# A change to a kernel

A Trainium2 kernel in raw Bass. Each change is traced through the code before it is run; then its result is given, and at the end why.

## The inputs

From the reference program:

~~~python
D_MODEL = 1024
BATCH = 1
SEQ = 1024
DEPTH = 1
DEC_BATCH = 8
DEC_SEQ = 16
PAST_LEN = 512
CHUNK = 64
HEAD_DIM = 64
N_HEADS = D_MODEL // HEAD_DIM
H_B = (5 * N_HEADS) // 16
H_C = (5 * N_HEADS) // 16
H_A = N_HEADS - H_B - H_C
D_MIX = N_HEADS * HEAD_DIM
D_IN = 3 * D_MIX + H_A
BAND_CHUNKS = 8
BAND = BAND_CHUNKS * CHUNK
REL_CLIP = 128
N_REL = 2 * REL_CLIP + 1
Q_BLOCK = 128
N_GROUPS = 4
EXPERTS_PER_GROUP = 4
N_EXPERTS = N_GROUPS * EXPERTS_PER_GROUP
TOP_K = 2
D_EXPERT = D_MODEL // 4
D_PLE = 256
FORGET_BIAS = 2.0
EPS = 1e-6
ATTN_SCALE = HEAD_DIM ** -0.5
NEG_INF = -1e30
kernel_name = 'streaming_hybrid_fox_band_stickbreak_hmoe'
~~~

The reference program's inputs, by name, type and shape:

~~~text
x_prompt: float32 [1, 1024, 1024]
x_sample: float32 [8, 16, 1024]
p_prompt: float32 [1, 1, 1024, 256]
p_sample: float32 [1, 8, 16, 256]
cache_a_k: float32 [1, 8, 512, 6, 64]
cache_a_v: float32 [1, 8, 512, 6, 64]
cache_a_logf: float32 [1, 8, 512, 6]
cache_b_k: float32 [1, 8, 512, 5, 64]
cache_b_v: float32 [1, 8, 512, 5, 64]
cache_c_k: float32 [1, 8, 512, 5, 64]
cache_c_v: float32 [1, 8, 512, 5, 64]
norm_mix: float32 [1, 1024]
w_in: float32 [1, 1024, 3078]
b_f: float32 [1, 6]
g_qa: float32 [1, 64]
g_ka: float32 [1, 64]
g_qb: float32 [1, 64]
g_kb: float32 [1, 64]
rel_bias: float32 [1, 5, 257]
g_mix_out: float32 [1, 1024]
w_out: float32 [1, 1024, 1024]
norm_ffn: float32 [1, 1024]
w_router_group: float32 [1, 1024, 4]
b_router_group: float32 [1, 4]
w_router_expert: float32 [1, 1024, 16]
b_router_expert: float32 [1, 16]
w_exp_gate: float32 [1, 16, 1024, 256]
w_exp_up: float32 [1, 16, 1024, 256]
w_exp_down: float32 [1, 16, 256, 1024]
w_ple: float32 [1, 256, 1024]
norm_ple: float32 [1, 1024]
w_ple_gate: float32 [1, 1024, 1024]
~~~

## The kernel

This version passes the check below. Parts that the changes do not touch are left out, as marked.

~~~python
from contextlib import ExitStack
import concourse.bass as bass
from concourse import mybir
F32 = mybir.dt.float32
F32R = mybir.dt.float32r
BF16 = mybir.dt.bfloat16
ACT = mybir.ActivationFunctionType
ALU = mybir.AluOpType
AX = mybir.AxisListType
ds = bass.ds
P = 128
D = 1024
KD = D // P
SEQ = 1024
NB, TS = 8, 16
PAST = 512
TOK = SEQ + NB * TS
NT = TOK // P
QT = SEQ // P
H, HD = 16, 64
HA, HB, HC = 6, 5, 5
# ... lines 22 to 24 left out
EXT = 768
PT = PAST // P
NE, NG, EG, DE = 16, 4, 4, 256
DP = 256
ROWS = 104
BS = 2 * ROWS
BLOCKS = (2 * TOK - NE) // BS + NE
PAIRS = (BLOCKS + 1) // 2
LEAST_PAIRS = ((2 * TOK + BS - 1) // BS + 1) // 2
# ... lines 34 to 39 stand in the diff
SCALE = HD ** -0.5
def wait(e, sem, count, own=None):
# ... lines 42 to 44 left out
    if own is not None and not isinstance(count, int):
        e.sem_inc(own, 1)
class Steps:
    def __init__(self, e, sem, base, own=None):
        self.e, self.sem, self.base, self.n, self.own = e, sem, base, 0, own
    def then(self, ins):
        self.n += 1
        ins.then_inc(self.sem, 1)
        wait(self.e, self.sem, self.base + self.n, self.own)
# ... lines 54 to 83 left out
def fill_matrices(pool, c, s):
# ... lines 85 to 88 left out
        s.then(pool.affine_select(out=v, in_=v, compare_op=op, fill=fill, base=base,
                                  pattern=pattern, channel_multiplier=mult))
# ... lines 91 to 104 left out
    rows = c["block_rows"]
# ... lines 106 to 118 left out
def causal_scores(pe, c, score, qT, kT, q):
    two = range(2)
# ... lines 121 to 123 left out
    for lo in range(0, P * (q + 1), 512):
        hi = min(lo + 512, P * (q + 1))
        for e in two:
            rows = slice(HD * e, HD * e + HD)
# ... lines 128 to 130 left out
def projection(nc, c, a, dram, h, early):
    with ExitStack() as ctx:
        sb = lambda n, s, d=F32: ctx.enter_context(nc.sbuf_tensor(n, s, d))
        ps = lambda n, s: ctx.enter_context(nc.psum_tensor(n, s, F32))
        used = []
        def sem(n):
            used.append(ctx.enter_context(nc.semaphore(n)))
            return used[-1]
        two = range(2)
# ... lines 140 to 145 left out
        ZS, XS, QS = 4, 3, 4
# ... lines 147 to 153 left out
        late = h[:, 4:4 + XS, :].rearrange("p g n -> p (g n)")
        stage = [late[:, SEQ * u:SEQ * u + SEQ].rearrange("p (k n) -> p k n", k=KD) for u in range(XS)]
        biasx = late[0:HB, 0:EXT]
        cp = late[0:HA, 0:2 * SEQ].rearrange("h (i n) -> h i n", i=2)
# ... lines 158 to 177 left out
        tp = score[:, 0, :].rearrange("p (u n) -> p u n", u=2)
# ... lines 179 to 239 left out
        with nc.Block() as block:
# ... lines 241 to 409 left out
            def _(act):
# ... lines 411 to 420 left out
                def rows(n):
# ... lines 422 to 495 left out
            def _(dve):
# ... lines 497 to 515 left out
                def scale_heads(U):
# ... lines 517 to 527 left out
                    for i, (lo, hi) in enumerate(((0, na), (na, nh))):
                        if lo < hi:
                            part = row[:, HD * lo:HD * hi].rearrange("p (h d) -> p h d", d=HD)
                            ins = dve.tensor_tensor(part, part, gk[:, i, :].unsqueeze(1).to_broadcast([P, hi - lo, HD]), ALU.mult)
# ... lines 532 to 634 left out
    for half in range(2):
# ... lines 636 to 639 left out
def sample_values(pe, out, pt_new, pt_past, v, cv):
    both = v[:, QT, :].unsqueeze(1).to_broadcast([P, 2, HD])
    pe.matmul(out.rearrange("p (e d) -> p e d", d=HD), pt_new, both, start=True, stop=False, skip_group_check=True)
    for kt in range(PT):
        for j in range(NB // 2):
            rows = slice(2 * TS * j, 2 * TS * j + 2 * TS)
# ... lines 646 to 655 left out
def norm_heads(dve, row, sm, gmo, m2):
    for g, (h0, nh) in enumerate(GROUPS):
        cols = slice(HD * h0, HD * (h0 + nh))
        ins = dve.scalar_tensor_tensor(out=m2[:, cols], in0=row[:, cols], scalar=sm[:, g:g + 1], in1=gmo[:, cols],
                                       op0=ALU.mult, op1=ALU.mult)
    return ins
def heads(nc, c, a, dram, merged, released, early, late, mixw):
    name = "heads_"
    with ExitStack() as ctx:
        sb = lambda n, s, d=F32: ctx.enter_context(nc.sbuf_tensor(name + n, s, d))
        ps = lambda n, s: ctx.enter_context(nc.psum_tensor(name + n, s, F32))
        def sem(n):
            released.append(ctx.enter_context(nc.semaphore(name + n)))
            return released[-1]
        two = range(2)
# ... lines 671 to 683 left out
        spare = lambda i, n: early["ring"][:, NT * 2 * HD + P * i:NT * 2 * HD + P * (i + n)]
# ... lines 685 to 691 left out
        tp = ps("turn", [P, 2, 512])
# ... lines 693 to 698 left out
        for g, (h0, nh) in enumerate(pairs):
            if nh == 2:
                tiles = [(q, q) for q in ([0, 7, 3, 6, 2, 5, 1, 4] if band(g) else [7, 6, 5, 4, 0, 3, 1, 2] if forget(g) else [7, 0, 6, 1, 5, 2, 4, 3])]
            else:
                tiles = [(7, 0), (6, 1), (5, 2), (4, 3)]
# ... lines 704 to 758 left out
        with nc.Block() as block:
            @block.sync
            def _(sp):
                def load_tokens(g):
# ... lines 763 to 769 left out
                    else:
                        for t, src in ((qT, j), (kT, KD + j)):
                            for e in two:
                                rows = dram["qkT"][src, HD * (h0 % 2):HD * (h0 % 2) + HD, :]
# ... lines 774 to 776 left out
                    for e in range(nh):
                        if forget(g):
                            load_forget_bias(sp, dram, h0 + e, bias[u][:, e, :], bias_loaded[u])
                        elif band(g):
                            at = P * EXT * (h0 + e - HA)
                            rows = bass.AP(dram["bias"].tensor, at + P - 1, [[EXT - 1, P], [1, PAST + P]])
# ... lines 783 to 832 left out
            def _(pe):
                ident, identb = c["ident"], c["identb"]
                def scores(U):
# ... lines 836 to 846 left out
                    rows = lambda e: slice(HD * e, HD * e + HD)
# ... lines 848 to 852 left out
                    if not prompt(U):
# ... lines 854 to 859 left out
                        for e in parts(U):
                            for j in range(NB // 2):
                                some = slice(2 * TS * j, 2 * TS * j + 2 * TS)
# ... lines 863 to 869 left out
                    for i in two:
                        for e in parts(U):
                            some = keys(U, e)[4 * i:4 * i + 4]
# ... lines 873 to 894 left out
                def values(U):
# ... lines 896 to 903 left out
                    at = {b: x for x, b in enumerate(blocks[U])}
# ... lines 905 to 989 left out
            def _(dve):
# ... lines 991 to 1034 left out
                def write(U):
# ... lines 1036 to 1056 left out
                    rows = op[:, s, P:2 * P].rearrange("p (e d) -> p e d", d=HD)
# ... lines 1058 to 1064 left out
                    elif soft(U):
                        ins = dve.tensor_tensor(out(q[0]), rows, by.unsqueeze(2).to_broadcast([P, nh, HD]), ALU.mult)
# ... lines 1067 to 1069 left out
                for x in range(NU + 2):
# ... lines 1071 to 1089 left out
                    if x == NU - 2:
                        dve.wait_ge(mixw["gmo_loaded"], 16)
                        dve.wait_ge(mixw["m_scale"], 1)
                        norm_heads(dve, merged[:, 0, :], mixw["sm"][:, 0, :], mixw["gmo"], mixw["m2"]).then_inc(mixw["m_normed"], 1)
# ... lines 1094 to 1097 left out
def over_tile_steps(e, step):
# ... lines 1099 to 1102 left out
        step(2 * m + 1, 1, m)
    step(NT - 1, 0, NT // 2)
# ... lines 1105 to 1111 stand in the diff
        sem = lambda n: ctx.enter_context(nc.semaphore("mix_" + n))
        two = range(2)
        w_out, w_low, w_r, b_r, gmo, gff, gcol = (mixw[n] for n in ("w_out", "w_low", "w_r", "b_r", "gmo", "gff", "gcol"))
# ... lines 1115 to 1121 left out
        mT = [mixw["mT"]] + [pair_mT[n % 2][:, :, :] for n in range(1, NT)]
        mT_low = [mixw["mT_low"]] + [pair_low[n % 2][:, :, :] for n in range(1, NT)]
        hT = sb("hT", [P, KD, P])
# ... lines 1125 to 1131 stand in the diff
        x_loaded = [sem(f"x_loaded{u}") for u in two]
        act_chain, m_scale, m_normed, m_turned = (mixw[n] for n in ("act_chain", "m_scale", "m_normed", "m_turned"))
# ... lines 1134 to 1153 left out
        with nc.Block() as block:
            @block.sync
            def _(sp):
# ... lines 1157 to 1162 left out
                sp.dma_start(g_ple[:, :], a["norm_ple_cols"]).then_inc(gate_loaded, 16)
                for n in range(NT):
                    if n + 2 < NT:
                        load(n + 2)
# ... lines 1167 to 1172 stand in the diff
            def _(pe):
                def turn(src, dst, ready, copied, n, done):
# ... lines 1175 to 1231 left out
            def _(act):
                def scale_heads(n):
                    wait(act, m_normed, n - 1)
                    group_scale(act, c, merged[:, n, :], sq, sm[:, n % 2, :], act_chain, 6 * n)
                    act.sem_inc(m_scale, 1)
# ... lines 1237 to 1248 left out
                def copies(src, dst, turned, free, count, n, done):
                    for half in two:
                        act.wait_ge(turned, 2 * n + half + 1)
                        wait(act, free, count)
                        act.activation(dst[:, 4 * half:4 * half + 4, :].rearrange("p j n -> p (j n)"), src[:, half, :],
                                       ACT.Copy).then_inc(done, 1)
# ... lines 1255 to 1276 left out
            def _(dve):
                def norm_merged(n):
                    dve.wait_ge(m_scale, n + 1)
                    wait(dve, m_turned, 2 * n)
                    norm_heads(dve, merged[:, n, :], sm[:, n % 2, :], gmo, m2[n]).then_inc(m_normed, 1)
                def norm_rows(n):
                    dve.wait_ge(h_scale, n + 1)
                    wait(dve, x_stored[n % 2], 16 * (n // 2))
# ... lines 1285 to 1341 left out
            def _(pool):
# ... lines 1343 to 1347 left out
                pool.iota(counts_i["lane"][:, :], pattern=[[0, 1]], base=0, channel_multiplier=1).then_inc(iotas, 1)
# ... lines 1349 to 1358 left out
                pool.memset(zeros[:, :], 0.0).then_inc(zero_made, 1)
                pool.wait_ge(zero_made, 1)
                spread = zeros[:, :].unsqueeze(1).to_broadcast([ROWS, 4, D // 4])
                for j in range(4 * LEAST_PAIRS, 4 * PAIRS):
                    pool.dma_start(dram["grouped"][j * ROWS:(j + 1) * ROWS, :].rearrange("p (i n) -> p i n", i=4), spread)\
                        .then_inc(zeroed, 16)
# ... lines 1365 to 1371 stand in the diff
        sem = lambda n: ctx.enter_context(nc.semaphore("moe_" + n))
        two = range(2)
        U32 = mybir.dt.uint32
        LATE = NT - EARLY_PLE
        SB2 = 2 * SLOTBLOCKS
        FT = DE // P
# ... lines 1378 to 1383 stand in the diff
        spare = lambda lo, n: taken[:, lo:lo + n]
        t16, M1, M2 = (spare(NT * NE * i, NT * NE).rearrange("p (n g e) -> p n g e", n=NT, g=NG) for i in range(3))
        M, pos = (spare(NT * NE * i, NT * NE).rearrange("p (n e) -> p n e", n=NT) for i in (3, 4))
        cmp = spare(NT * NE * 5, NT * NE).rearrange("p (e n) -> p e n", e=NE)
        M12 = spare(NT * NE, 2 * NT * NE).rearrange("p (k n e) -> p k n e", k=2, n=NT)
# ... lines 1389 to 1391 left out
        before = sb("before", [P, NE + 1])
        first_two = sb("first_two", [P, 2, NE])
        owner_two = sb("owner_two", [P, 2])
        bown = sb("bown", [P, SLOTBLOCKS])
        half_ = sb("half", [P, 1])
        slotf, part = (sb(n, [P, 2, NT]) for n in ("slotf", "part"))
        part_i = sb("part_i", [P, 2, NT], mybir.dt.int32)
        part_b, row_b = (sb(n, [P, 2, NT], BF16) for n in ("part_b", "row_b"))
# ... lines 1400 to 1419 stand in the diff
        turned_x = sb("xT", [P, 2 * KD * BS])
        xT = [turned_x[:, KD * BS * u:KD * BS * u + KD * BS].rearrange("p (k n) -> p k n", k=KD) for u in two]
        half_words = lambda lo, n: turned_x[:, lo:lo + n // 2].bitcast(BF16)
        at_row = half_words(0, 2 * NT * ROWS).rearrange("p (k n r) -> p k n r", k=2, n=NT)
        at_part = half_words(NT * ROWS, 2 * NT * SB2).rearrange("p (k n b) -> p k n b", k=2, n=NT)
# ... lines 1425 to 1430 stand in the diff
        hid_high, hid_low = (sb(n, [P, FT * BS], F32R) for n in ("hid_high", "hid_low"))
# ... lines 1432 to 1438 stand in the diff
        hT_low = [hT_both[:, 2 * D + D * u:3 * D + D * u].rearrange("p (k n) -> p k n", k=KD) for u in two]
        wg_high = [sb(f"wg_high{i}", [P, KD, 512], F32R) for i in two]
        ssq = sb("ssq", [P, NT])
        rstd = sb("rstd", [P, NT])
# ... lines 1443 to 1449 stand in the diff
        chosen = sem("chosen")
        counted = sem("counted")
        owned = sem("owned")
        two_owned = sem("two_owned")
# ... lines 1454 to 1459 stand in the diff
        split_high = sem("split_high")
# ... lines 1461 to 1477 left out
        y_stored = sem("y_stored")
# ... lines 1479 to 1485 stand in the diff
        late_loaded = [sem(f"late_loaded{i}") for i in range(LATE)]
        pled_half = sem("pled_half")
        ple_copied = sem("ple_copied")
# ... lines 1489 to 1524 left out
        with nc.Block() as block:
            @block.sync
            def _(sp):
                def step(b, u, m, last):
                    if last != "past":
                        e = sp.value_load(owner[0:1, ds(b, 1)], min_val=0, max_val=NE - 1)
                        if isinstance(b, int) and b == 1:
                            sp.wait_ge(x_loaded, 32)
                            sp.wait_ge(late_pled, 2 * LATE)
# ... lines 1534 to 1536 left out
                        if isinstance(b, int) and b == 1:
                            for i in range(LATE):
                                sp.wait_ge(late_copied, 2 * i + 2)
                                sp.dma_start(dram["ple"][P * i:P * i + P, :], late_pq[i]).then_inc(late_stored, 16)
                    if last == "past":
                        wait(sp, upped, b - 1, own)
                        sp.dma_start(wp, a["w_ple"].rearrange("(k p) n -> p k n", p=P)).then_inc(wp_loaded, 16)
                        sp.dma_start(pT, a["pT"][0:EARLY_PLE].rearrange("i p k n -> p i k n")).then_inc(p_loaded, 16)
                    if not (isinstance(b, int) and b < 2):
                        wait(sp, y_taken, YC * (b - 1), own)
                        sp.dma_start(block_rows(b - 2), y).then_inc(y_stored, 16)
                    if last == "past":
# ... lines 1549 to 1567 stand in the diff
                    sp.dma_start(a["y"][(NT - 1) * P:NT * P, 512 * half:512 * half + 512],
                                 yo[:, (NT - 1) % 2, 512 * half:512 * half + 512]).then_inc(out_stored[(NT - 1) % 2], 16)
# ... lines 1570 to 1572 left out
            def _(pool):
                def gather(b, u):
                    second = isinstance(b, int) and b == 1
                    if isinstance(b, int) and b == 2:
                        pool.wait_ge(turned, TG)
# ... lines 1578 to 1584 stand in the diff
                        rows_of = lambda t: index[:, u, t:t + 1]
                    for t in two:
                        pool.indirect_dma_start(out=(xg_second if second else xg)[:, t, :], out_offset=None, in_=dram["x_rows"],
                                                in_offset=bass.IndirectOffsetOnAxis(ap=rows_of(t), axis=0))\
                            .then_inc(x_second_loaded if second else x_loaded, 16)
                def step(b, u, m, last):
# ... lines 1591 to 1596 left out
                    if isinstance(b, int) and b == 1:
                        pool.wait_ge(late_stored, 16 * LATE)
                    pool.dma_start(wd[u], a["w_ed"][ds(e, 1)].rearrange("a (f p) n -> p (a f) n", p=P))\
# ... lines 1600 to 1606 stand in the diff
                wait(pool, y_stored, 32 * pairs + 16, pool_turns)
                def gather_rows(n):
# ... lines 1609 to 1613 left out
                def scale(n):
# ... lines 1615 to 1617 left out
                    pool.tensor_tensor(rstd[:, n:n + 1], rstd[:, n:n + 1], counts["root"][:, :], ALU.pow).then_inc(scaled, 1)
# ... lines 1619 to 1625 left out
            def _(pe):
# ... lines 1627 to 1677 left out
                        up(u, 1, 0)
                        up(u, 1, 1).then_inc(upped, 1)
                def late(i, half):
                    wait(pe, late_copied, 2 * i + half - 3)
                    for k in range(KP):
                        mm = pe.matmul(gu[:, i % 2, half, :], pT_first[:, i, k, :], wp_first[:, k, 512 * half:512 * half + 512],
                                       start=(k == 0), stop=(k == KP - 1))
                    mm.then_inc(late_pled, 1)
                def ple(n, halves=two):
                    pe.wait_ge(p_loaded, 16)
                    for half in halves:
                        if n == 0 and half == 1:
                            pe.wait_ge(y_taken, 2 * YC * pairs)
                        wait(pe, ple_copied, 2 * n + half - 1)
# ... lines 1692 to 1705 left out
                def gate(n, half):
# ... lines 1707 to 1710 left out
                    for k in range(KD):
                        for i, (xs, ws) in enumerate(((hT, wg), (hT_low, wg_high), (hT, wg_high))):
                            mm = pe.matmul(gu[:, u, half, :], xs[u][:, k, :], ws[half][:, k, :],
                                           start=(k == 0 and i == 0), stop=(k == KD - 1 and i == 2))
                    if half == 1:
# ... lines 1716 to 1743 stand in the diff
                pe.wait_ge(wp_loaded, 16)
                pe.wait_ge(y_taken, 2 * YC * pairs - 1)
                for n in range(EARLY_PLE - 1):
                    ple(n)
# ... lines 1748 to 1757 left out
            def _(act):
                def copies(b, u):
                    for g in range(TG):
                        act.wait_ge(turned, TG * b + g + 1)
                        wait(act, upped, b - 1)
                        act.activation(xT[u][:, 2 * g:2 * g + 2, :].rearrange("p j n -> p (j n)"), tp[:, g % 2, 0:2 * BS],
                                       ACT.Copy).then_inc(copied, 1)
                def step(b, u, m, last):
                    if behind(b):
# ... lines 1767 to 1769 left out
                        act.activation(sig[:, :], gu[:, uu, 0, 0:FT * BS], ACT.Sigmoid).then_inc(opened, 1)
# ... lines 1771 to 1773 left out
                        act.activation(last_high if last == "past" else hid_high[:, :], sig[:, :], ACT.Copy).then_inc(raised, 1)
                    if last is None:
                        copies(b + 1, 1 - u)
                    if last != "past":
                        act.wait_ge(down_loaded[u], 16 * (m + 1))
                        wait(act, downed, YC * (b - 1))
                        act.activation(wd_high[u], wd[u], ACT.Copy).then_inc(down_split, 1)
# ... lines 1781 to 1787 stand in the diff
                        wait(act, gated, n - 1)
                        act.activation(hT[n % 2][:, 4 * half:4 * half + 4, :].rearrange("p j n -> p (j n)"), tp[:, half, :],
                                       ACT.Copy).then_inc(h_copied, 1)
# ... lines 1791 to 1800 left out
                def open_last():
                    n = NT - 1
                    act.wait_ge(scaled, n + 1)
                    wait(act, finished, n - 1)
                    for half in two:
# ... lines 1806 to 1811 stand in the diff
                for i in two:
# ... lines 1813 to 1828 stand in the diff
                    copy_ple(n)
                copy_ple(EARLY_PLE - 1, (0,))
                copy_rows(0)
                copy_ple(EARLY_PLE - 1, (1,))
# ... lines 1833 to 1840 left out
            def _(dve):
# ... lines 1842 to 1848 left out
                def take(b, to):
                    if to is y:
                        wait(dve, y_stored, 16 * b)
                    for t in two:
                        for half in two:
                            dve.wait_ge(downed, YC * b + 2 * t + half + 1)
                            dve.tensor_copy(to[:, t, 512 * half:512 * half + 512], yp[0:ROWS, half, :]).then_inc(y_taken, 1)
                def step(b, u, m, last):
                    if not behind(b):
                        split()
                    else:
# ... lines 1860 to 1863 left out
                        dve.tensor_tensor(sig[:, :], sig[:, :], gu[:, uu, 1, 0:FT * BS], ALU.mult).then_inc(multiplied, 1)
# ... lines 1865 to 1873 left out
                    if last != "past":
                        dve.wait_ge(down_split, b + 1)
                        dve.tensor_tensor(wd_low[u], wd[u], wd_high[u].bitcast(F32), ALU.subtract).then_inc(down_lowered, 1)
                def add_first():
# ... lines 1878 to 1882 left out
                    for half, signal in ((0, half_added), (1, added)):
                        some = slice(512 * half, 512 * half + 512)
                        dve.scalar_tensor_tensor(out=h[:, 0, some], in0=rows[0][:, 1, some], scalar=gates[:, 1, 0:1],
                                                 in1=h[:, 0, some], op0=ALU.mult, op1=ALU.add).then_inc(signal, 1)
# ... lines 1887 to 1893 left out
                def lower(n):
                    for half in two:
# ... lines 1896 to 1899 left out
                        dve.tensor_tensor(lo, tp[:, half, :], hi.bitcast(F32), ALU.subtract).then_inc(h_lowered, 1)
                def finish(n):
                    u = n % 2
                    s = Steps(dve, finish_chain, n)
                    if n < EARLY_PLE:
                        dve.wait_ge(ple_copied, 2 * n + 2)
                    else:
# ... lines 1907 to 1913 stand in the diff
                    u = n % 2
                    s = Steps(dve, finish_chain, n)
                    dve.wait_ge(late_loaded[n - EARLY_PLE], 16)
                    wait(dve, out_stored[u], 16 * (n // 2))
# ... lines 1918 to 1924 stand in the diff
                bc = lambda x: x.unsqueeze(2).to_broadcast([P, NT, 4])
                G = logits[:, :, 0:NG]
                E4 = logits[:, :, NG:].rearrange("p n (g e) -> p n g e", e=EG)
                desc_b = counts["desc"][:, :].unsqueeze(1).to_broadcast([P, NT, 4])
# ... lines 1929 to 1935 left out
                kn = lambda x: x[:, :, :, :].rearrange("p k n b -> p (k n) b")
# ... lines 1937 to 1948 left out
                dve.sem_inc(chosen, 1)
                t(dve.tensor_tensor(ge[:, :, :], G, bc(mg[:, :]), ALU.subtract))
                t(dve.tensor_tensor(m1[:, :], m2[:, :], m1[:, :], ALU.subtract))
                dve.sem_inc(to_act, 1)
# ... lines 1953 to 1963 left out
                t(dve.tensor_tensor(both, both, pos[:, :, :].unsqueeze(1).to_broadcast([P, 2, NT, NE]), ALU.mult))
                t(dve.tensor_reduce(slotf[:, :, :], both, AX.X, ALU.add))
                t(dve.tensor_scalar(part[:, :, :], slotf[:, :, :], -0.5 * (ROWS - 1), 1.0 / ROWS, ALU.add, ALU.mult))
                t(dve.tensor_copy(part_i[:, :, :], part[:, :, :]))
# ... lines 1968 to 1988 stand in the diff
                t(dve.tensor_tensor(token_f[:, :], token_f[:, :], tab[0:ROWS, SB2:2 * SB2], ALU.add))
                t(dve.tensor_copy(table[:, :], token_f[:, :]))
                dve.sem_inc(table_ready, 1)
                t(dve.tensor_tensor(bcmp[:, :, :], counts["block"][:, 0:SLOTBLOCKS].unsqueeze(2).to_broadcast([P, SLOTBLOCKS, NE]),
# ... lines 1993 to 1998 left out
                dve.sem_inc(owned, 1)
# ... lines 2000 to 2016 left out
def program(nc, a, dram):
    with ExitStack() as ctx:
        sb = lambda n, s, d=F32: ctx.enter_context(nc.sbuf_tensor(n, s, d))
        sem = lambda n: ctx.enter_context(nc.semaphore(n))
# ... lines 2021 to 2024 left out
        logits = sb("logits", [P, NT, NG + NE])
        gates = sb("gates", [P, 2, NT])
        slots = sb("slots", [P, 2, NT], mybir.dt.uint32)
        owner = sb("owner", [1, SLOTBLOCKS + 1], mybir.dt.int32)
        merged = h
        counts = {n: sb(n + "_counts", [P, w]) for n, w in COUNTS + (("ones", NE), ("root", 1), ("fresh", NE * NT))}
        counts |= {n + "_b": sb(n + "_counts_b", [P, dict(COUNTS)[n]], BF16) for n in ("block", "row")}
        g_ple = sb("norm_ple_cols", [P, KD])
        with nc.sbuf_tensor("w_gate_raw", [P, 2, KD, 512], F32) as raw:
            wg_raw = [raw[:, i, :, :] for i in range(2)]
        wg = [sb(n, [P, KD, 512], F32R) for n in ("w_high", "w_low")]
        with ExitStack() as both:
            early = {"w_high": wg[0], "w_low": wg[1]}
            early |= {n: both.enter_context(nc.sbuf_tensor(n, [P, 4 * 512], F32)) for n in ("ring", "z")}
# ... lines 2039 to 2051 left out
            early["score"] = attention.enter_context(nc.psum_tensor("score", [P, 2, SEQ], F32))
            released = projection(nc, c, a, dram, h, early)
            sbb = lambda n, s, d=F32: both.enter_context(nc.sbuf_tensor(n, s, d))
            with nc.sbuf_tensor("past1", [P, KD * 512], F32) as past1, nc.sbuf_tensor("w_out1", [P, KD, 512], F32) as wide:
# ... lines 2056 to 2058 left out
            late = {"kT1": k1[:, :], "v1": v1[:, :].rearrange("p (n w) -> p n w", n=NT),
                    "ckT1": past1[:, 0:NB // 2 * PAST].rearrange("p (j n) -> p j n", j=NB // 2),
                    "cv1": past1[:, NB // 2 * PAST:KD * 512].rearrange("p (b t d) -> p b t d", b=NB, t=PT)}
            mixw = {"w_out": [past1[:, :].rearrange("p (k n) -> p k n", k=KD), wide[:, :, :]],
# ... lines 2063 to 2065 left out
            mixw |= {n: wg[0][:, 2 * i:2 * i + 2, :].rearrange("p a (b n) -> p (a b) n", n=P)
                     for n, i in (("mT", 1), ("mT_low", 2))}
            mixw["score"] = early["score"]
            mixw |= {n: sem(n) for n in ("gmo_loaded", "act_chain", "m_scale", "m_normed", "m_turned")}
# ... lines 2070 to 2078 stand in the diff
    from concourse.bass_utils import run_bass_kernel_spmd
    i = {k: np.asarray(v) for k, v in inputs.items()}
    x = np.concatenate([i["x_prompt"][0], i["x_sample"].reshape(NB * TS, D)])
    p = np.concatenate([i["p_prompt"][0, 0], i["p_sample"][0].reshape(NB * TS, DP)])
    kc = np.concatenate([i["cache_a_k"][0], i["cache_b_k"][0], i["cache_c_k"][0]], axis=2)
    vc = np.concatenate([i["cache_a_v"][0], i["cache_b_v"][0], i["cache_c_v"][0]], axis=2)
    cols = lambda v: v[0].reshape(-1, P).T
# ... lines 2086 to 2108 left out
    arrays, a, dram = {}, {}, {}
# ... lines 2110 to 2114 left out
    for name, shape in scratch.items():
        dram[name] = nc.dram_tensor("scratch_" + name, shape, F32, kind="Internal").ap()
# ... lines 2117 to 2119 left out
    def rows(t, lo, n, prompt, keep=0):
# ... lines 2121 to 2129 left out
~~~

## The check

Each version is built for the chip and then run in the instruction-level simulator with its race detector on. The run must end, and the outputs must be finite and agree with the reference within bounds. A version can fail by a data race, a semaphore race, a deadlock, NaN or inf, wrong values, a read of memory that it has not written, or a refusal by the build. The simulator fills memory that was never written with NaN and refuses most reads of bytes that still belong to an earlier tile.

## Change 1, to the kernel above

~~~diff
--- before.py
+++ after.py
@@ -34,6 +34,7 @@
 SLOTBLOCKS = 2 * PAIRS + 2
 COUNTS = (("desc", 4), ("step", NT), ("block", 2 * SLOTBLOCKS), ("row", ROWS), ("tile", NT), ("lane", 1))
 EARLY_PLE = 5
+KEPT = NT - EARLY_PLE
 OPEN = (7, 6, 5)
 EPS = 1e-6
 NEG = -1e30
@@ -1105,7 +1106,7 @@
     step(NT, 1, NT // 2)
 def among(x):
     return not isinstance(x, int) or 0 <= x < NT
-def mixing(nc, c, a, dram, merged, h, logits, released, mixw, x_stored, wg_raw, g_ple, counts, gate_loaded):
+def mixing(nc, c, a, dram, merged, h, logits, released, mixw, x_stored, wg_raw, g_ple, counts, gate_loaded, first_loaded):
     with ExitStack() as ctx:
         sb = lambda n, s, d=F32: ctx.enter_context(nc.sbuf_tensor("mix_" + n, s, d))
         ps = lambda n, s: ctx.enter_context(nc.psum_tensor("mix_" + n, s, F32))
@@ -1125,7 +1126,7 @@
         sq = mixw["spare"][:, 0:D]
         sm = mixw["sm"]
         sh = sb("sh", [P, 2])
-        zeros = mixw["spare"][0:ROWS, D:D + D // 4]
+        zeros = sb("zeros", [ROWS, D // 4])
         tm, tx = (mixw["score"][:, i, :].rearrange("p (u n) -> p u n", u=2) for i in two)
         om = ps("om", [P, 2, 512])
         lg = ps("lg", [P, 512])
@@ -1167,6 +1168,10 @@
                     if n in (2, 4):
                         i = n // 2 - 1
                         sp.dma_start(wg_raw[i], gv[:, :, 512 * i:512 * i + 512]).then_inc(gate_loaded, 16)
+                    if n == 5:
+                        sp.dma_start(mixw["wp"], a["w_ple"].rearrange("(k p) n -> p k n", p=P)).then_inc(first_loaded, 16)
+                        sp.dma_start(mixw["pT"], a["pT"][EARLY_PLE:EARLY_PLE + KEPT].rearrange("i p k n -> p i k n"))\
+                          .then_inc(first_loaded, 16)
                     sp.wait_ge(x_normed, n + 1)
                     sp.dma_start(dram["x_rows"][n * P:n * P + P, :], xn[:, n % 2, :]).then_inc(x_stored[n % 2], 16)
             @block.tensor
@@ -1365,7 +1370,7 @@
                 for s in released:
                     pool.sem_clear(s)
                 pool.wait_ge(zeroed, 16 * 4 * (PAIRS - LEAST_PAIRS))
-def moe(nc, c, a, dram, h, logits, gates, slots, owner, x_stored, wg_raw, wg, g_ple, counts, gate_loaded):
+def moe(nc, c, a, dram, h, logits, gates, slots, owner, x_stored, wg_raw, wg, g_ple, counts, gate_loaded, first_loaded, first_ple):
     with ExitStack() as ctx:
         sb = lambda n, s, d=F32: ctx.enter_context(nc.sbuf_tensor("moe_" + n, s, d))
         ps = lambda n, s: ctx.enter_context(nc.psum_tensor("moe_" + n, s, F32))
@@ -1378,6 +1383,7 @@
         KP = DP // P
         TG = KD // 2
         YC = 4
+        second_up = sb("second_up", [P, 4 * D])
         ge, gs, t4, gh, le, l2, oh1, oh2 = (sb(n, [P, NT, 4]) for n in ("ge", "gs", "t4", "gh", "le", "l2", "oh1", "oh2"))
         mg, m1, m2, pg, w1, den = (sb(n, [P, NT]) for n in ("mg", "m1", "m2", "pg", "w1", "den"))
         taken = sb("y", [P, 2 * D])
@@ -1400,20 +1406,22 @@
         token_f = sb("token_f", [ROWS, SB2])
         table = sb("table", [ROWS, SB2], U32)
         index = sb("index", [ROWS, 2, 2], U32)
+        first_f = sb("first_f", [ROWS, 4])
+        first_table = sb("first_table", [ROWS, 4], U32)
         lane, tiles = counts["lane"], counts["tile"]
-        with nc.sbuf_tensor("moe_room_low", [P, 14 * D], F32R) as low:
-            wd_low = [low[:, 8 * D + 2 * D * u:10 * D + 2 * D * u].rearrange("p (f n) -> p f n", f=FT) for u in two]
-        room = sb("room", [P, 14 * D])
+        with nc.sbuf_tensor("moe_room_low", [P, 10 * D], F32R) as low:
+            wd_low = [low[:, 4 * D + 2 * D * u:6 * D + 2 * D * u].rearrange("p (f n) -> p f n", f=FT) for u in two]
+        room = sb("room", [P, 10 * D])
         cols = lambda lo, n: room[:, lo:lo + n]
-        wgu = [cols(4 * D * u, 4 * D).rearrange("p (k f) -> p k f", k=KD) for u in two]
-        wd = [cols(8 * D + 2 * D * u, 2 * D).rearrange("p (f n) -> p f n", f=FT) for u in two]
-        xg, xg_second = (s[0:ROWS, :].rearrange("p (t n) -> p t n", t=2) for s in (cols(12 * D, 2 * D), taken[:, :]))
-        wp_first = cols(4 * D, 2 * D).rearrange("p (k n) -> p k n", k=KP)
-        pT_first = cols(6 * D, LATE * DP).rearrange("p (i k n) -> p i k n", i=LATE, k=KP)
+        wgu = [w.rearrange("p (k f) -> p k f", k=KD) for w in (cols(0, 4 * D), second_up[:, :])]
+        wd = [cols(4 * D + 2 * D * u, 2 * D).rearrange("p (f n) -> p f n", f=FT) for u in two]
+        xg, xg_second = (s[0:ROWS, :].rearrange("p (t n) -> p t n", t=2) for s in (cols(8 * D, 2 * D), taken[:, :]))
+        wp_first = first_ple["wp"]
+        pT_first = first_ple["pT"]
         wp = cols(0, 2 * D).rearrange("p (k n) -> p k n", k=KP)
         pT = cols(2 * D, EARLY_PLE * DP).rearrange("p (i k n) -> p i k n", i=EARLY_PLE, k=KP)
-        pq = cols(4 * D, 6 * D).rearrange("p (n d) -> p n d", n=6)
-        rows = [cols(10 * D + 2 * D * u, 2 * D).rearrange("p (k n) -> p k n", k=2) for u in two]
+        pq = [second_up[:, D * i:D * i + D] for i in range(4)] + [cols(4 * D + D * i, D) for i in two]
+        rows = [cols(6 * D + 2 * D * u, 2 * D).rearrange("p (k n) -> p k n", k=2) for u in two]
         yo = taken[:, :].rearrange("p (u n) -> p u n", u=2)
         with nc.sbuf_tensor("moe_last_hid", [P, 2 * KD * BS], F32R) as last_hid:
             last_high, last_low = (last_hid[:, FT * BS * i:FT * BS * i + FT * BS] for i in two)
@@ -1425,6 +1433,9 @@
         token = half_words(NT * (ROWS + SB2), 4 * NT * SB2).rearrange("p (k n i b) -> p k n i b", k=2, n=NT, i=2)
         at = NT * (ROWS + 3 * SB2)
         bcmp = turned_x[:, at:at + SLOTBLOCKS * NE].rearrange("p (b e) -> p b e", b=SLOTBLOCKS)
+        at += SLOTBLOCKS * NE
+        at_first = half_words(at, 2 * NT * 4).rearrange("p (k n b) -> p k n b", k=2, n=NT)
+        token_first = half_words(at + NT * 4, 4 * NT * 4).rearrange("p (k n i b) -> p k n i b", k=2, n=NT, i=2)
         sq = turned_x[:, 0:D]
         gate_e = [turned_x[:, D + D * u:2 * D + D * u] for u in two]
         sig = sb("sig", [P, FT * BS])
@@ -1432,7 +1443,7 @@
         y = taken[0:ROWS, :].rearrange("p (t n) -> p t n", t=2)
         y_last = xg
         with nc.sbuf_tensor("moe_late_ple", [P, 4 * D], F32) as late_ple:
-            late_pq = [cols(10 * D + D * i, D) if i < 2 else late_ple[:, D * i:D * i + D] for i in range(LATE)]
+            late_pq = [cols(6 * D + D * i, D) if i < 2 else late_ple[:, D * i:D * i + D] for i in range(LATE)]
         hT_both = sb("wd_high", [P, 4 * D], F32R)
         wd_high = [hT_both[:, 2 * D * u:2 * D * u + 2 * D].rearrange("p (f n) -> p f n", f=FT) for u in two]
         hT = [hT_both[:, D * u:D * u + D].rearrange("p (k n) -> p k n", k=KD) for u in two]
@@ -1443,7 +1454,7 @@
         tp = ps("tp", [P, 2, 512])
         gu = ps("gu", [P, 2, 2, 512])
         yp = ps("yp", [P, 2, 512])
-        rank, cp, tab = yp[:, 0, :], yp[:, 1, :], tp[:, 0, :]
+        rank, cp, tab, first_tab = yp[:, 0, :], yp[:, 1, :], tp[:, 0, :], tp[:, 1, :]
         chain = sem("route_chain")
         to_act = sem("to_act")
         from_act = sem("from_act")
@@ -1454,6 +1465,9 @@
         at_part_made = sem("at_part_made")
         at_row_made = sem("at_row_made")
         lanes_made = sem("lanes_made")
+        tiles_made = sem("tiles_made")
+        first_tabled = sem("first_tabled")
+        first_ready = sem("first_ready")
         tabled = sem("tabled")
         indexed = sem("indexed")
         table_ready = sem("table_ready")
@@ -1479,7 +1493,6 @@
         dve_chain = sem("dve_chain")
         wp_loaded = sem("wp_loaded")
         p_loaded = sem("p_loaded")
-        first_loaded = sem("first_loaded")
         late_pled = sem("late_pled")
         late_copied = sem("late_copied")
         late_stored = sem("late_stored")
@@ -1549,19 +1562,18 @@
                         for t in two:
                             wait(sp, y_taken, YC * b - 2 + 2 * t, own)
                             sp.dma_start(block_rows(b - 1)[:, t, :], y_last[:, t, :]).then_inc(y_stored, 16)
-                sp.dma_start(wp_first, a["w_ple"].rearrange("(k p) n -> p k n", p=P)).then_inc(first_loaded, 16)
-                sp.dma_start(pT_first, a["pT"][EARLY_PLE:NT].rearrange("i p k n -> p i k n")).then_inc(first_loaded, 16)
                 sp.wait_ge(two_owned, 1)
                 over_blocks(sp, step, begun=True)
                 def load_late(n):
-                    sp.dma_start(pq[:, n % 6, :], dram["ple"][P * (n - EARLY_PLE):P * (n - EARLY_PLE) + P, :])\
+                    sp.dma_start(pq[n % 6], dram["ple"][P * (n - EARLY_PLE):P * (n - EARLY_PLE) + P, :])\
                       .then_inc(late_loaded[n - EARLY_PLE], 16)
                 for n in range(NT - 1):
                     sp.wait_ge(finished, n + 1)
                     sp.dma_start(a["y"][n * P:n * P + P, :], yo[:, n % 2, :]).then_inc(out_stored[n % 2], 16)
                     if n == 0:
-                        load_late(EARLY_PLE)
-                    if EARLY_PLE < n + 6 < NT:
+                        for i in range(EARLY_PLE, 6):
+                            load_late(i)
+                    if n + 6 < NT:
                         load_late(n + 6)
                 for half in two:
                     sp.wait_ge(finished, NT + half)
@@ -1578,7 +1590,10 @@
                     elif not second:
                         wait(pool, turned, TG * b, pool_turns)
                     if isinstance(b, int):
-                        rows_of = lambda t: table[:, 2 * b + t:2 * b + t + 1]
+                        if b == 2:
+                            pool.wait_ge(table_ready, 1)
+                        source = first_table if b < 2 else table
+                        rows_of = lambda t: source[:, 2 * b + t:2 * b + t + 1]
                     else:
                         pool.tensor_copy(index[:, u, :], table[:, ds(2 * b, 2)]).then_inc(indexed, 1)
                         wait(pool, indexed, b - 2, pool_turns)
@@ -1600,7 +1615,7 @@
                         .then_inc(down_loaded[u], 16)
                 for u in two:
                     pool.wait_ge(x_stored[u], 16 * ((NT + 1 - u) // 2))
-                pool.wait_ge(table_ready, 1)
+                pool.wait_ge(first_ready, 1)
                 gather(0, 0)
                 gather(1, 1)
                 pairs = over_blocks(pool, step)
@@ -1716,28 +1731,36 @@
                         mm.then_inc(gated, 1)
                     elif n == NT - 1:
                         mm.then_inc(last_half, 1)
+                pe.wait_ge(first_loaded, 32)
+                for i in two:
+                    late(i, 0)
+                    late(i, 1)
                 pe.wait_ge(chosen, 1)
                 ranks = rank[:, 0:NT * NE].rearrange("p (n e) -> p n e", e=NE)
                 pe.matmul(cp[:, 0:NE], c["ones"][:, :], S[:, NT - 1, :], start=True, stop=True)
                 pe.matmul(ranks, c["keep_stick"][:, :], M[:, :, :], start=True, stop=False, skip_group_check=True)
                 pe.matmul(ranks[:, 1:NT, :], c["ones"][:, :], S[:, 0:NT - 1, :], start=False, stop=True, skip_group_check=True)\
                   .then_inc(counted, 1)
-                pe.wait_ge(first_loaded, 32)
-                late(0, 0)
-                late(0, 1)
-                late(1, 0)
+                late(2, 0)
+                late(2, 1)
+                for k in two:
+                    pe.wait_ge(at_row_made, k + 1)
+                    for n in range(NT):
+                        mm = pe.matmul(first_tab[0:ROWS, 0:8], at_row[:, k, n, :],
+                                       token_first[:, k, n, :, :].rearrange("p a b -> p (a b)"),
+                                       start=(k == 0 and n == 0), stop=(k == 1 and n == NT - 1))
+                mm.then_inc(first_tabled, 1)
+                late(3, 0)
+                late(3, 1)
+                pe.wait_ge(tiles_made, 1)
                 pe.wait_ge(lanes_made, 1)
                 for k in two:
-                    pe.wait_ge(at_row_made, k + 1)
                     for n in range(NT):
                         mm = pe.matmul(tab[0:ROWS, 0:2 * SB2], at_row[:, k, n, :],
                                        token[:, k, n, :, :].rearrange("p a b -> p (a b)"),
                                        start=(k == 0 and n == 0), stop=(k == 1 and n == NT - 1))
                 mm.then_inc(tabled, 1)
-                late(1, 1)
-                for i in range(2, LATE):
-                    late(i, 0)
-                    late(i, 1)
+                pe.wait_ge(first_ready, 1)
                 pe.wait_ge(table_ready, 1)
                 turn(0, 0, 0, range(TG))
                 pairs = over_blocks(pe, step)
@@ -1781,7 +1804,7 @@
                 def copy_ple(n, halves=two):
                     for half in halves:
                         act.wait_ge(pled_half, 2 * n + half + 1)
-                        act.activation(pq[:, n % 6, 512 * half:512 * half + 512], yp[:, half, :], ACT.Copy).then_inc(ple_copied, 1)
+                        act.activation(pq[n % 6][:, 512 * half:512 * half + 512], yp[:, half, :], ACT.Copy).then_inc(ple_copied, 1)
                 def copy_rows(n):
                     for half in two:
                         act.wait_ge(h_turned, 2 * n + half + 1)
@@ -1806,6 +1829,11 @@
                         act.wait_ge(gated if half else last_half, n + 1 if half else 1)
                         act.activation(gate_e[n % 2][:, 512 * half:512 * half + 512], gu[:, n % 2, half, :], ACT.Sigmoid,
                                        scale=rstd[:, n:n + 1]).then_inc(gate_opened, 1)
+                def copy_late(i, half):
+                    act.wait_ge(late_pled, 2 * i + half + 1)
+                    act.activation(late_pq[i][:, 512 * half:512 * half + 512], gu[:, i % 2, half, :], ACT.Copy).then_inc(late_copied, 1)
+                copy_late(0, 0)
+                copy_late(0, 1)
                 act.wait_ge(gate_loaded, 16 * 3)
                 for u in two:
                     act.wait_ge(x_stored[u], 16 * ((NT + 1 - u) // 2))
@@ -1813,16 +1841,17 @@
                     for k in range(KD):
                         act.activation(wg_high[i][:, k, :], wg_raw[i][:, k, :], ACT.Copy, scale=g_ple[:, k:k + 1])\
                            .then_inc(split_high, 1)
+                        if k in (2, 5):
+                            copy_late(i + 1, k // 3)
                 act.wait_ge(to_act, 1)
                 act.activation(gs[:, :, :], ge[:, :, :], ACT.Exp)
                 act.activation(w1[:, :], m1[:, :], ACT.Exp).then_inc(from_act, 1)
                 act.wait_ge(at_part_made, 1)
                 act.activation(token[:, :, :, 1, :].rearrange("p k n b -> p (k n) b"),
                                at_part[:, :, :, :].rearrange("p k n b -> p (k n) b"), ACT.Copy, scale=lane[:, :]).then_inc(lanes_made, 1)
-                for i in range(LATE):
-                    for half in two:
-                        act.wait_ge(late_pled, 2 * i + half + 1)
-                        act.activation(late_pq[i][:, 512 * half:512 * half + 512], gu[:, i % 2, half, :], ACT.Copy).then_inc(late_copied, 1)
+                for i in range(3, LATE):
+                    copy_late(i, 0)
+                    copy_late(i, 1)
                 copies(0, 0)
                 over_blocks(act, step)
                 for n in range(EARLY_PLE - 1):
@@ -1907,7 +1936,7 @@
                         dve.wait_ge(late_loaded[n - EARLY_PLE], 16)
                     dve.wait_ge(gate_opened, n + 1)
                     wait(dve, out_stored[u], 16 * (n // 2))
-                    s.then(dve.tensor_tensor(yo[:, u, :], pq[:, n % 6, :], gate_e[u], ALU.mult))
+                    s.then(dve.tensor_tensor(yo[:, u, :], pq[n % 6], gate_e[u], ALU.mult))
                     dve.tensor_tensor(yo[:, u, :], yo[:, u, :], h[:, n, :], ALU.add).then_inc(finished, 1)
                 def finish_last():
                     n = NT - 1
@@ -1918,7 +1947,7 @@
                     for half in two:
                         some = slice(512 * half, 512 * half + 512)
                         dve.wait_ge(gate_opened, n + half + 1)
-                        s.then(dve.tensor_tensor(yo[:, u, some], pq[:, n % 6, some], gate_e[u][:, some], ALU.mult))
+                        s.then(dve.tensor_tensor(yo[:, u, some], pq[n % 6][:, some], gate_e[u][:, some], ALU.mult))
                         dve.tensor_tensor(yo[:, u, some], yo[:, u, some], h[:, n, some], ALU.add).then_inc(finished, 1)
                 s = Steps(dve, chain, 0)
                 t = s.then
@@ -1968,21 +1997,32 @@
                 t(dve.tensor_copy(part_b[:, :, :], part_i[:, :, :]))
                 t(dve.scalar_tensor_tensor(out=row_b[:, :, :], in0=part_b[:, :, :], scalar=-float(ROWS), in1=slotf[:, :, :],
                                            op0=ALU.mult, op1=ALU.add))
-                t(dve.tensor_tensor(kn(at_part), counts["block_b"][:, :].unsqueeze(1).to_broadcast([P, 2 * NT, SB2]),
-                                    part_b[:, :, :].rearrange("p k n -> p (k n)").unsqueeze(2).to_broadcast([P, 2 * NT, SB2]),
-                                    ALU.is_equal))
-                dve.sem_inc(at_part_made, 1)
+                parts_of = lambda w: (counts["block_b"][:, 0:w].unsqueeze(1).to_broadcast([P, 2 * NT, w]),
+                                      part_b[:, :, :].rearrange("p k n -> p (k n)").unsqueeze(2).to_broadcast([P, 2 * NT, w]),
+                                      ALU.is_equal)
+                tiles_of = lambda w: tiles[:, :].unsqueeze(1).unsqueeze(3).to_broadcast([P, 2, NT, w])
+                t(dve.tensor_tensor(kn(at_first), *parts_of(4)))
+                t(dve.tensor_tensor(token_first[:, :, :, 0, :], at_first[:, :, :, :], tiles_of(4), ALU.mult))
+                t(dve.tensor_scalar(token_first[:, :, :, 1, :].rearrange("p k n b -> p (k n) b"), kn(at_first), lane[:, :], None,
+                                    ALU.mult))
+                for k in two:
+                    t(dve.tensor_tensor(at_row[:, k, :, :], counts["row_b"][:, :].unsqueeze(1).to_broadcast([P, NT, ROWS]),
+                                        row_b[:, k, :].unsqueeze(2).to_broadcast([P, NT, ROWS]), ALU.is_equal))
+                    dve.sem_inc(at_row_made, 1)
                 t(dve.tensor_tensor(first_two[:, :, :], counts["block"][:, 0:2].unsqueeze(2).to_broadcast([P, 2, NE]),
                                     cum.unsqueeze(1).to_broadcast([P, 2, NE]), ALU.is_ge))
                 t(dve.tensor_reduce(owner_two[:, :], first_two[:, :, :], AX.X, ALU.add))
                 t(dve.tensor_copy(owner[:, 0:2], owner_two[0:1, :]))
                 dve.sem_inc(two_owned, 1)
-                t(dve.tensor_tensor(token[:, :, :, 0, :], at_part[:, :, :, :],
-                                    tiles[:, :].unsqueeze(1).unsqueeze(3).to_broadcast([P, 2, NT, SB2]), ALU.mult))
-                for k in two:
-                    t(dve.tensor_tensor(at_row[:, k, :, :], counts["row_b"][:, :].unsqueeze(1).to_broadcast([P, NT, ROWS]),
-                                        row_b[:, k, :].unsqueeze(2).to_broadcast([P, NT, ROWS]), ALU.is_equal))
-                    dve.sem_inc(at_row_made, 1)
+                dve.wait_ge(first_tabled, 1)
+                t(dve.tensor_scalar(first_f[:, :], first_tab[0:ROWS, 0:4], float(P), None, ALU.mult))
+                t(dve.tensor_tensor(first_f[:, :], first_f[:, :], first_tab[0:ROWS, 4:8], ALU.add))
+                t(dve.tensor_copy(first_table[:, :], first_f[:, :]))
+                dve.sem_inc(first_ready, 1)
+                t(dve.tensor_tensor(kn(at_part), *parts_of(SB2)))
+                dve.sem_inc(at_part_made, 1)
+                t(dve.tensor_tensor(token[:, :, :, 0, :], at_part[:, :, :, :], tiles_of(SB2), ALU.mult))
+                dve.sem_inc(tiles_made, 1)
                 t(dve.tensor_copy(slots[:, :, :], slotf[:, :, :]))
                 dve.wait_ge(tabled, 1)
                 t(dve.tensor_scalar(token_f[:, :], tab[0:ROWS, 0:SB2], float(P), None, ALU.mult))
@@ -2070,9 +2110,13 @@
             heads(nc, c, a, dram, merged, released, early, late, mixw)
             x_stored = [sem(f"x_rows_stored{u}") for u in range(2)]
             gate_loaded = sem("gate_loaded")
-            mixing(nc, c, a, dram, merged, h, logits, released, mixw, x_stored, wg_raw, g_ple, counts, gate_loaded)
+            first_loaded = sem("first_ple_loaded")
+            mixw["wp"] = early["ring"][:, :].rearrange("p (k n) -> p k n", n=D)
+            mixw["pT"] = early["z"][:, D:D + KEPT * DP].rearrange("p (i k n) -> p i k n", i=KEPT, n=P)
+            mixing(nc, c, a, dram, merged, h, logits, released, mixw, x_stored, wg_raw, g_ple, counts, gate_loaded, first_loaded)
             attention.close()
-        moe(nc, c, a, dram, h, logits, gates, slots, owner, x_stored, wg_raw, [w[:, :, :] for w in wg], g_ple, counts, gate_loaded)
+        moe(nc, c, a, dram, h, logits, gates, slots, owner, x_stored, wg_raw, [w[:, :, :] for w in wg], g_ple, counts, gate_loaded,
+            first_loaded, mixw)
 def kernel(**inputs):
     import numpy as np
     import concourse.bacc as bacc
~~~

### Trace

1. The hunks, in order.
 - `KEPT = NT - EARLY_PLE` = 9 - 5 = 4.
 - `mixing` takes `first_loaded`; `zeros` leaves `mixw["spare"]` for its own [104, 256] tensor.
 - SP in `mixing`, at n == 5, issues two DMAs into `mixw["wp"]` and `mixw["pT"]`.
 - `moe` gains `first_ple`, `second_up` [P, 4D], `first_f`, `first_table`; `room` shrinks from 14D to 10D and its views are renumbered; `pq` becomes a list.
 - `at_first` and `token_first` sit in `turned_x`; `first_tab` is `tp[:, 1, :]`.
 - Semaphores `tiles_made`, `first_tabled`, `first_ready` are added; `first_loaded` moves to `program`.
 - SP loses the two first loads; the `load_late` calls are reworded.
 - Pool gathers blocks 0 and 1 from `first_table` after `first_ready`.
 - PE reorders `late` and adds the small table matmul; ACT interleaves `copy_late`; DVE reorders the routing.
 - `program` places `wp` in `ring` and `pT` in `z[:, D:]`.

2. Shapes of the moved loads. `ring` is [P, 2048]; with n = 1024, k = 2 = KP. `z` is [P, 2048]; D + 4·256 = 2048 ends exactly at its edge, and the view is [P, 4, 2, 128]. The DRAM slice `a["pT"][5:9]` is unchanged. Each DMA adds 16 and `pe.wait_ge(first_loaded, 32)` needs both in full, which by the Trainium skill's DMA page is the only count that means landed data.

3. Does something in `mixing` still use those bytes? The old `zeros` was `spare[:, D:D+256]` and `sq` is `spare[:, 0:D]`. If `spare` is `z`, the new `pT` would meet the old `zeros`, which now has its own tensor, and `sq` keeps z[0:D], disjoint from z[D:2D]. The definitions of `spare`, `gmo`, `sm` and `m2` are left out (2063 to 2065), so no collision in `ring` can be read from the print. Heads' use of `ring` precedes this block.

4. Do `ring` and `z` live long enough? The `moe(...)` call stands outside `with ExitStack() as both`, so both are released first. `ring` and `z` are the first tensors entered after `wg`. `second_up` is the first tensor printed in `moe`, 4·1024 words = 2048 + 2048, so it covers the same bytes. Its first writer is the load of `wgu[1]` at b = 1. That step has `sp.wait_ge(late_pled, 2 * LATE)` = 8, which the eighth `late` matmul group raises. PE waited for `first_loaded` earlier, so load, reads and overwrite are ordered. The later `pq[0..3]` come after the blocks. This closes.

5. The renumbered room. Old wgu[1] 4D to 8D is now `second_up`; old 8D to 14D is now 4D to 10D. wd: 4D, 6D; xg: 8D; rows: 6D, 8D; late_pq[0..1]: 6D to 8D = wd[1]; pq[4..5]: 4D to 6D = wd[0]. `wd_low` in the aliasing tensor uses 4D + 2D·u, equal to `wd`. `pT` in cols ends at 2D + 1280, inside wgu[0]. Each old overlap is kept. Pool's `wait_ge(late_stored, 16 * LATE)` precedes the wd[1] load. Growth is only the small tables, plus 1 KiB per partition for `zeros` in `mixing`; no full total can be formed.

6. `turned_x` limits. BLOCKS = 2288//208 + 16 = 27, PAIRS = 14, SLOTBLOCKS = 30, SB2 = 60. `turned_x` has 16·208 = 3328 words. `at` = 9·(104+180) = 2556; `bcmp` ends at 3036; `at_first` takes 36 words to 3072; `token_first` 72 words to 3144. All fit, with no overlap. PE reads `token_first` before `first_tabled`, and ACT's `copies` need `turned`, which follows `pe.wait_ge(first_ready, 1)`.

7. The small table. `parts_of(4)` compares `part_b` with block columns 0..3; blocks 0 and 1 use columns 2b + t = 0..3. `token_first` is written in both halves before the first `sem_inc(at_row_made, 1)`, each `t(...)` waiting on its own completion. PE waits for `at_row_made` k + 1, so lhsT [P, 104] and rhs [P, 8] are ready. The output is `first_tab[0:104, 0:8]`, 18 matmuls in one group. DVE takes 128·[0:4] + [4:8], matching the large table. Each DVE operation has one PSUM input, as the Trainium skill's PSUM page requires. Tile numbers to 8 and lanes to 127 are exact in bf16.

8. Banks. `first_tab` is tp bank 1, `tab` tp bank 0, rank and cp the yp banks, `late` the four gu banks. DVE reads bank 1 and PE writes bank 0: different banks. `turn` writes tp only after `first_ready` and `table_ready`. `late(2,0)` reuses the bank of `late(0,0)` and waits for `late_copied` 1; `late(3,1)` waits for 4. Those copies use the same half order, so counts match.

9. Is there a cycle? ACT: copies 0.0, 0.1; in i = 0 at k = 2 and 5, copies 1.0, 1.1; in i = 1, copies 2.0, 2.1; then `to_act`. PE: four late groups, `chosen`, ranks, `counted`, late 2. ACT at copy 2.0 waits for `late_pled` 5, so for `chosen`. DVE raises `chosen` before `to_act`, and `from_act` can only come after `to_act`. PE's late 2 needs copies 0.0 and 0.1 only. DVE's `from_act` wait thus ends. Late 3 needs copies 1.0 and 1.1. `at_part_made` follows `first_ready`, then `lanes_made` and `tiles_made` release the big table; copies 3 follow on ACT. No cycle is found.

10. Gather earlier than before. `gather(1, 1)` writes `taken`, whose first 864 words hold t16, M1, M2, M, pos and cmp. It now starts after `first_ready` rather than `table_ready`. DVE in between touches at_part, part_b, token, slots, slotf, token_f, table, tab and counts; none is in `taken`. `M` is read by PE before `counted`. The column `cum` is used after `table_ready` also in the old order, where this gather could already run. The b == 2 gather has its own `pool.wait_ge(table_ready, 1)`, and later blocks follow it on the same queue.

11. ACT's `copy_late(0, ...)` runs before ACT's `x_stored` waits. Could `late_pq[0]`, room 6D to 7D, lie over `xn` while its store is in flight? From the base B after `wg`, room starts near B + 7000 words, so late_pq[0] is near B + 13100 to 14200. `mixing` tensors sit above what `both` keeps: ring and z take 4096, and the live `w_out` pair another 8192, plus k1 and v1. That points to `xn` above late_pq[0], but the exact placement is left out. Copies 1 onward come after the wait.

12. Remaining edits. `load_late`: n = 0 loads 5 and 6, n = 1 loads 7, n = 2 loads 8, as before. `two_owned` is raised after the rows but before the wait for `first_tabled`; PE's route to `first_tabled` does not need SP. `tiles_made` replaces the order that `at_row_made` gave for `token[..., 0, :]`. `first_loaded` is not in `released`, so no clear reaches it.

13. Weighing. No certain fault appears. The riskiest new access is PE reading `wp_first` in released `ring` bytes while `second_up` owns them, closed by `sp.wait_ge(late_pled, 2 * LATE)`. What remains open is placement: something of `mixing` in `ring`, or `xn` under late_pq[0], either of which would be a data race. A pass is the forecast.

Verdict before the run: it passes the check (chance of passing: 80 in 100).

### Result

The version passed the check.

## Why change 1 passed

A near version read memory that it had not written, or went out of bounds:

~~~text
RuntimeError: Attempt to read data for sbuf tensor moe_late_ple (id: 137) accessed memory that's potentially conflicting with
  - moe_wd_high (line 1375, 
~~~

From that version to this one (the hunks that bear on the fault; 5 others are left out):

~~~diff
--- before.py
+++ after.py
@@ -34,6 +34,6 @@
 SLOTBLOCKS = 2 * PAIRS + 2
 COUNTS = (("desc", 4), ("step", NT), ("block", 2 * SLOTBLOCKS), ("row", ROWS), ("tile", NT), ("lane", 1))
-EARLY_PLE = 4
-KEPT = 4
+EARLY_PLE = 5
+KEPT = NT - EARLY_PLE
 OPEN = (7, 6, 5)
 EPS = 1e-6
@@ -1445,5 +1444,5 @@
         y_last = xg
         with nc.sbuf_tensor("moe_late_ple", [P, 4 * D], F32) as late_ple:
-            late_pq = [cols(6 * D + D * i, D) if i < 2 else late_ple[:, D * (i - 2):D * (i - 1)] for i in range(LATE)]
+            late_pq = [cols(6 * D + D * i, D) if i < 2 else late_ple[:, D * i:D * i + D] for i in range(LATE)]
         hT_both = sb("wd_high", [P, 4 * D], F32R)
         wd_high = [hT_both[:, 2 * D * u:2 * D * u + 2 * D].rearrange("p (f n) -> p f n", f=FT) for u in two]
~~~

In the passing version `late_pq[2]` and `late_pq[3]` are `late_ple[:, D * i:D * i + D]`, so 2D to 4D. `late_ple` is released before `hT_both = sb("wd_high", [P, 4 * D], F32R)` is entered, and the view is meant to share those bytes: 2D to 4D is `wd_high[1]`. ACT first fills `wd_high[1]` at b = 1, after `act.wait_ge(down_loaded[u], 16 * (m + 1))`. The matching `wd[1]` load stands behind `pool.wait_ge(late_stored, 16 * LATE)`, so the stores have read the rows first. That order comes from the code.

The near version had EARLY_PLE = 4, so LATE = 5, and used `late_ple[:, D * (i - 2):D * (i - 1)]`. Entries 2 and 3 then lay in 0 to 2D, which is `wd_high[0]`. ACT fills that at b = 0, while SP issues the stores only at b = 1, and no printed wait holds the fill back. The message names both tensors, a read through `moe_late_ple` conflicting with `moe_wd_high`; that the read is SP's store of entry 2 or 3 is likely, since the message is cut off. Entry 4, at 2D to 3D, kept the protection.

The moved weights hold too: `sp.wait_ge(late_pled, 2 * LATE)`, count 8, stands in the b = 1 step, ahead of the left-out lines where the `wgu[1]` load that reuses `second_up` is expected.

On a chip. No chip run of this version is shown, and a pass in the simulator leaves that open.

The trace in hindsight. The forecast was right. Step 4 decided the moved loads and step 9 the new order of `late` and `copy_late`; their counts recount correctly. Step 5 quoted `pool.wait_ge(late_stored, 16 * LATE)` only for the `wd[1]` load. The trace did not ask where `late_pq[2]` and `late_pq[3]` lie in `wd_high`, the place where the near version broke, so its reasons are incomplete. Steps 3 and 11 rested on left-out placement; the pass shows no conflict there in the simulated layout. Step 11's position for `xn` was a guess, which the pass does not confirm as an address. The first placement doubt named in step 13, something of `mixing` in `ring`, did not appear in this run either.

To carry over. When a list of staged views over a released tensor is reindexed, find which half of the new owner each entry covers and check that this half's first write, not only the other half's, is ordered after the last read of the staged rows.
